# A change to a kernel

A Trainium2 kernel in raw Bass. Each change is traced through the code before it is run; then its result is given, and at the end why.

## The inputs

From the reference program:

~~~python
D_MODEL = 1024
BATCH = 1
SEQ = 512
DEPTH = 2
DEC_BATCH = 1
DEC_SEQ = 64
PAST_LEN = 128
CHUNK = 64
N_PAR_LAYERS = (DEPTH + 1) // 2
N_GM_LAYERS = DEPTH // 2
POOL_WINDOWS = (2, 4, 8, 16)
POOL_GROUPS = 4
POOL_GROUP_DIM = D_MODEL // 8
POOL_WIDTH = POOL_GROUPS * POOL_GROUP_DIM
POOL_STATE = max(POOL_WINDOWS) - 1
N_HEADS = 8
HEAD_DIM = D_MODEL // 16
N_KV_HEADS = 4
Q_PER_KV = N_HEADS // N_KV_HEADS
ATT_WIDTH = N_HEADS * HEAD_DIM
N_IDX_HEADS = 8
IDX_DIM = 64
TOPK_MAX = 256
Q_BLOCK = 128
ROPE_THETA = 500000.0
MIX_WIDTH = POOL_WIDTH + ATT_WIDTH
GM_CHUNK = 128
GM_HALF = D_MODEL
GM_GROUPS = 8
GM_GROUP_DIM = GM_HALF // GM_GROUPS
N_EXPERT_GROUPS = 4
EXPERTS_PER_GROUP = 8
N_EXPERTS = N_EXPERT_GROUPS * EXPERTS_PER_GROUP
TOPK_IN_GROUP = 2
D_EXPERT = D_MODEL // 4
MOE_BLOCK = 128
RMS_EPS = 1e-6
LN_EPS = 1e-5
kernel_name = "hybrid_pool_dsa_gmlp_hmoe_stream_step"
~~~

The reference program's inputs, by name, type and shape:

~~~text
x_prompt: float32 [1, 512, 1024]
x_sample: float32 [1, 64, 1024]
cache_k: float32 [1, 1, 128, 4, 64]
cache_v: float32 [1, 1, 128, 4, 64]
cache_idx_k: float32 [1, 1, 128, 64]
state_pool: float32 [1, 1, 15, 512]
norm_mix: float32 [2, 1024]
norm_ffn: float32 [2, 1024]
norm_final: float32 [1024]
par_w_in: float32 [1, 1024, 2120]
par_pool_w: float32 [1, 4, 128, 128]
par_pool_scale: float32 [1, 512]
par_w_out: float32 [1, 1024, 1024]
gm_w_in: float32 [1, 1024, 2048]
gm_ln_g: float32 [1, 1024]
gm_ln_b: float32 [1, 1024]
gm_ws: float32 [1, 8, 128, 128]
gm_bs: float32 [1, 8, 128]
gm_w_out: float32 [1, 1024, 1024]
moe_router_group: float32 [2, 1024, 4]
moe_router_expert: float32 [2, 1024, 32]
moe_w_gate: float32 [2, 32, 1024, 256]
moe_w_up: float32 [2, 32, 1024, 256]
moe_w_down: float32 [2, 32, 256, 1024]
~~~

## The kernel

This version passes the check below. Parts that the changes do not touch are left out, as marked.

~~~python
from contextlib import ExitStack
import numpy as np
import concourse.bass as bass
from concourse import mybir
F32 = mybir.dt.float32
F32R = mybir.dt.float32r
BF16 = mybir.dt.bfloat16
I32 = mybir.dt.int32
U32 = mybir.dt.uint32
ALU = mybir.AluOpType
ACT = mybir.ActivationFunctionType
AX = mybir.AxisListType
P = 128
D = 1024
C = D // P
# ... lines 16 to 18 left out
ROWS = [P] * (TP // P) + [TS]
T0 = [P * j for j in range(len(ROWS))]
NT = len(ROWS)
# ... lines 22 to 29 left out
NE, EG, NGRP = 32, 8, 4
FE = 256
BLK = 64
PAIRS = NE * BLK // P
MAIN = NE * BLK
NOV = 18
NPB = PAIRS + 1 + NOV // 2 + 1
STEPS = PAIRS + 1
# ... lines 38 to 40 left out
OVB = (NE + 2) * BLK
BIG = 1.0 * 2 ** 14
OOB = 1 << 15
# ... lines 44 to 52 left out
ROUND = 1.5 * 2.0 ** 29
CON = {}
_at = 0
for _name, _w in [("ident", P), ("cos", NT * 8), ("sin", NT * 8), ("tri", P), ("upper", P), ("ones", P),
                  ("iota", P), ("egrp", NE), ("base", NE), ("pick", NE), ("over", NE), ("iotak", NE), ("kept", NE), ("rcnt", NG * 16),
                  ("parts", 4 * NT)]:
# ... lines 59 to 61 left out
def constants():
# ... lines 63 to 78 left out
    put("iota", r)
    put("egrp", e // EG)
    put("base", e * BLK)
    put("pick", np.where(e < 6, -2.0, 0.01 * (e // 2)))
    put("over", (NE + e % 2 - 1) * BLK - e * BLK + BIG)
# ... lines 84 to 86 left out
    parts = np.zeros((P, 2, NT, 2), np.float32)
    for j in range(NT):
        for k in range(2):
            parts[:, 0, j, k], parts[:, 1, j, k] = 2 * T0[j] - OOB, 2 * r + k
    put("parts", parts.reshape(P, -1))
    return con
def build(nc, a, out):
    es = ExitStack()
    with es:
        sb = lambda name, shape, dt=F32: es.enter_context(nc.sbuf_tensor(name, shape, dt))
        sem = lambda name: es.enter_context(nc.semaphore(name))
        ps = [es.enter_context(nc.psum_tensor(f"bank{i}", [P, 512], F32)) for i in range(8)]
# ... lines 99 to 113 left out
        cbf = sb("cbf", [P, 2, P], BF16)
# ... lines 115 to 118 left out
        tab = sb("tab", [P, NPB, 2], I32)
        m8 = sb("m8", [P, 8])
        gates = sb("gates", [P, NT, 2])
        gix = sb("gix", [P, 2], I32)
        six = sb("six", [P, 2], I32)
        order_ = sb("order", [P, NE], I32)
        ovf = sb("ovf", [P, NOV + 2], I32)
        def c_(name, n=None):
            lo, hi = CON[name]
            v = con[:, lo:hi]
            return v.rearrange("p (a b) -> p a b", a=n) if n else v
        ident, cos, sin = c_("ident"), c_("cos", NT), c_("sin", NT)
        at = [0]
# ... lines 132 to 142 left out
        assert at[0] <= 8192
        at[0] = 8192
# ... lines 145 to 150 left out
        assert at[0] <= 24576
# ... lines 152 to 179 left out
        xT = mid[:, 2048:4096].rearrange("p (b c n) -> p b c n", b=2, c=C)
# ... lines 181 to 185 left out
        hTf = ring[:, 0:C * T].rearrange("p (c t) -> p c t", c=C)
        rounded = lambda name, shape, at: nc.alloc_sbuf_tensor_at(name, shape, F32R, offset=at)
        hTl = rounded("hT_low", [P, C, T], ring_at)
        hTh = rounded("hT_high", [P, C, T], hT_at)
        dwl = rounded("dw_low", [P, 2, C, 512], dw_at)
        high = [rounded(f"dw_high{i}", [P, C, 512], ring_at + 4 * lo) for i, lo in enumerate((4608, 8704))] * 3
        gTh = rounded("gated_high", [P, C, T], ring_at + 4 * 12800)
        gTl = rounded("gated_low", [P, C, T], ring_at + 4 * 17408)
        rq = mid[:, 2048:6144]
        rat = [0]
        def rcut(n, k=None):
# ... lines 197 to 214 stand in the diff
        most = rcut(2).unsqueeze(2)
        ret = rcut(2 * PAIRS).rearrange("p (h i) -> p h i", h=2)
        exc = rcut(NE)
        dlt = rcut(NE)
        slt = rcut(NT * NE, NT)
        slo = [rcut(NT * NE, NT) for _ in range(2)]
        slf = rcut(NT * 2, NT)
# ... lines 222 to 230 stand in the diff
        slhi = rcut(2 * 2 * NT).bitcast(I32).rearrange("p (h a) -> p h a", h=2)
        lim = lem[:, 0, 0:NE]
        mine, moved = lem[:, 1, 0:PAIRS], lem[:, 1, PAIRS:2 * PAIRS]
        now, had, gap = lem[:, 2, 0:1], lem[:, 2, 1:2], lem[:, 2, 2:3]
        shift, step_ = lem[:, 2, 4:6], lem[:, 3, 0:NE]
        colv = lem[:, 4, 0:PAIRS]
        by_half = lambda w: w.rearrange("p (i h) -> p h i", h=2)
        assert rat[0] <= 4096
        s_con, s_small, s_xl = sem("con_loaded"), sem("small_loaded"), [sem(f"x_loaded{j}") for j in range(NT)]
        s_cache, s_gain, s_wr = sem("cache_loaded"), sem("gain_loaded"), sem("router_loaded")
        s_dw, s_dwf = [sem(f"dense_loaded{b}") for b in range(2)], sem("dense_used")
# ... lines 242 to 260 left out
        s_lz, s_lg, s_m, s_cnt, s_slot = sem("logits_zeroed"), sem("logits"), sem("choices"), sem("counts"), sem("slots")
        s_dc, s_bf = sem("vector_chain"), sem("bf16_consts")
        s_ovf, s_nrm4 = sem("overflow_table"), sem("gate_exp_in")
        s_ge, s_gat = sem("gate_exp"), sem("gates")
        s_tab, s_tabc = sem("slots_inverted"), sem("slot_tab_written")
# ... lines 266 to 270 left out
        s_lg3, s_lgc, s_root4, s_xt1 = (sem("logits_of_three_tiles"), sem("three_tiles_logits_copied"), sem("last_root"),
# ... lines 272 to 281 left out
        s_xt, s_xte, s_gud = sem("x_turned"), sem("xT_copied"), sem("gate_up_done")
# ... lines 283 to 288 left out
        o_wgu, o_wd, o_xg, o_t, o_te, o_gu = ([sem(f"ov_{n}{l}") for l in L2] for n in
                                              ("gate_up_loaded", "down_loaded", "gathered", "turned", "xT", "gate_up"))
# ... lines 291 to 302 left out
        UNIT = {t: n for n, t in enumerate(t for t in tasks if t[0] not in ("turn", "index"))}
# ... lines 304 to 308 left out
        logit_bank = (ps[6], ps[4])
# ... lines 310 to 317 left out
        def _(sp):
# ... lines 319 to 344 left out
            def weights(w, l, e, dst, signal):
                sp.dma_start(dst, a[w][l, bass.ds(e, 1)].rearrange("e (p c) n -> p (e c) n", c=C)).then_inc(signal, 16)
# ... lines 347 to 350 left out
            def downs(l, es_, dst, signal):
                for k in range(2):
                    sp.dma_start(dst[:, k], a["moe_w_down"][l, bass.ds(es_[k], 1)]
                                 .rearrange("e (p c) n -> p (e c) n", c=2)).then_inc(signal, 16)
            def store_rows(n, l, tiles=range(NT)):
                for j in tiles:
                    sp.wait_ge(s_h, NT * n + j + 1)
                    sp.dma_start(h_rows[l][T0[j]:T0[j] + ROWS[j], :], row(n, j)[0:ROWS[j], :]).then_inc(s_hst[j % 2], 16)
            def experts(l):
# ... lines 360 to 382 left out
                npairs = sp.value_load(ovf[0:1, NOV + 1:NOV + 2], min_val=0, max_val=NOV // 2)
                with sp.If(npairs > 0):
                    with sp.Fori(0, npairs) as m:
                        sp.wait_ge(o_d[l], m + 1)
                        es_ = [sp.value_load(ovf[0:1, bass.ds(2 * m + k, 1)], min_val=0, max_val=NE - 1) for k in range(2)]
                        for k, e in enumerate(es_):
                            weights("moe_w_gate", l, e, wgu[0][:, k, 0], o_wga[l])
                        for k, e in enumerate(es_):
                            weights("moe_w_up", l, e, wgu[0][:, k, 1], o_wgu[l])
                        for k, e in enumerate(es_):
# ... lines 393 to 431 left out
            downs(0, (4, 5), wdn[2], s_wd[2])
            sp.wait_ge(s_rope, 2 * NT)
            for o, lo, w in ((2, OK_, 256), (3, OV, 256), (4, OKI, 64)):
                dst = out[o][0, 0] if o == 4 else out[o][0, 0].rearrange("t h d -> t (h d)")
                sp.dma_start(dst.rearrange("(j p) n -> p j n", p=P), R[:, 0:4, lo:lo + w]).then_inc(s_kvo, 16)
                dst = out[o + 4][0, 0] if o == 4 else out[o + 4][0, 0].rearrange("t h d -> t (h d)")
                sp.dma_start(dst, R[0:TS, 4, lo:lo + w]).then_inc(s_kvo, 16)
            store_rows(1, 0, range(0, 3))
            sp.wait_ge(s_pv, NU)
            downs(0, (2, 3), wdn[1], s_wd[1])
            store_rows(1, 0, range(3, 4))
# ... lines 443 to 450 stand in the diff
                sp.wait_ge(s_xg[b], 16)
            third_pair(0, 0)
            load_gain(2)
            experts(0)
            combine(0)
            dense(8)
            for b in range(2):
                sp.dma_start(*((lng, a["gm_ln_g"][0].partition_broadcast(P)) if b else
                               (lnb, a["gm_ln_b"][0].partition_broadcast(P)))).then_inc(s_gml, 16)
            sp.dma_start(wsr, a["gm_ws"][0].rearrange("g t s -> t g s")).then_inc(s_gml, 16)
            load_router(1)
# ... lines 462 to 464 left out
            sp.dma_start(gbT, a["gm_bs"][0].partition_broadcast(P)).then_inc(s_gbt, 16)
            dense(10)
            sp.wait_ge(s_ln, NT)
            sp.dma_start(out[10][0, 0], v[0:TS, 4, :]).then_inc(s_gvo, 16)
            dense(11)
            dense(12)
            gate_ups(1, (0, 1), 0, (0,))
            downs(1, (4, 5), wdn[2], s_wd[2])
            third_pair(1, 1)
            gate_ups(1, (0, 1), 0, (1,))
            store_rows(3, 1, range(0, 3))
# ... lines 476 to 483 stand in the diff
            third_pair(1, 0)
            downs(1, (2, 3), wdn[1], s_wd[1])
            load_gain(4)
            experts(1)
            combine(1)
            for j in range(NT):
                sp.wait_ge(s_h, 4 * NT + j + 1)
                dst = out[0][0, T0[j]:T0[j] + P, :] if j < 4 else out[1][0]
                sp.dma_start(dst, row(4, j)[0:ROWS[j], :]).then_inc(s_hst[j % 2], 16)
            sp.wait_ge(s_hst[0], 16 * 9)
            sp.wait_ge(s_hst[1], 16 * 6)
# ... lines 495 to 497 left out
        def _(pool):
            done = [0]
            def link(ins):
                done[0] += 1
                ins.then_inc(s_pc, 1)
                pool.wait_ge(s_pc, done[0])
# ... lines 504 to 513 left out
            for g in range(NG):
# ... lines 515 to 521 left out
                pool.tensor_tensor(dst[:, XP0:XP0 + 16], src[:, XP0:XP0 + 16], c_("rcnt", NG)[:, g, :], ALU.mult)
# ... lines 523 to 526 left out
            def carry(signal, to, before):
                pool.wait_ge(signal, before)
                pool.tensor_tensor(cell[:, to:to + 1], cell[:, 4:5], cell[:, 5:6], ALU.add).then_inc(signal, 1)
            def gather(l, n, b, signal):
                pool.indirect_dma_start(xg[:, b, :], None, h_rows[l], bass.IndirectOffsetOnAxis(ap=tab[:, n, 0:1], axis=0),
                                        bounds_check=T - 1, oob_is_err=False).then_inc(signal, 16)
            def scatter(l, i, b):
                pool.wait_ge(s_yea, i + 1 + STEPS * l)
                pool.wait_ge(s_yed, i + 1 + STEPS * l)
                pool.indirect_dma_start(y_rows[l], bass.IndirectOffsetOnAxis(ap=tab[:, COLUMN[i], 1:2], axis=0), yb[:, b, :], None,
                                        bounds_check=2 * T - 1, oob_is_err=False).then_inc(s_sc[b], 16)
            def weights_low(q):
                for k in range(2):
                    pool.wait_ge(s_hi, 2 * (q - 7) + k + 1)
                    part = dw[:, q % 2, 4 * k:4 * k + 4, :]
                    pool.tensor_tensor(dwl[:, q % 2, 4 * k:4 * k + 4, :], part, high[q - 7][:, 4 * k:4 * k + 4, :].bitcast(F32),
                                       ALU.subtract).then_inc(s_lo, 1)
            def hT_low(j, written, before):
                pool.wait_ge(written, before + j + 1)
# ... lines 546 to 552 stand in the diff
                pool.wait_ge(s_rt4, 2 * (l + 1))
                for b in range(2):
                    gather(l, b, b, s_xg[b])
                pool.wait_ge(s_tabk, l + 1)
                for i in range(STEPS):
                    b = i % 2
                    if i + 2 <= STEPS:
                        pool.wait_ge(s_xt, i + 1 + STEPS * l)
                        if i + 2 < STEPS:
                            gather(l, COLUMN[i + 2], b, s_xg[b])
                        else:
                            gather(l, STEPS, b, o_xg[l])
                    scatter(l, i, b)
                pool.wait_ge(s_ovf, l + 1)
                npairs = pool.value_load(ovf[0:1, NOV + 1:NOV + 2], min_val=0, max_val=NOV // 2)
                with pool.If(npairs > 0):
# ... lines 569 to 571 left out
                    with pool.Fori(0, npairs) as m:
                        pool.wait_ge(o_t[l], m + 1)
                        carry(o_cry[l], 2 * l + 1, 7 * m + 1)
                        pool.tensor_copy(gix[:, :], tab[:, bass.ds(m + STEPS + 1, 1), :].rearrange("p a v -> p (a v)")).then_inc(o_cry[l], 1)
# ... lines 576 to 580 left out
                        pool.tensor_copy(six[:, :], tab[:, bass.ds(m + STEPS, 1), :].rearrange("p a v -> p (a v)")).then_inc(o_cry[l], 1)
# ... lines 582 to 601 left out
        def _(act):
            def copy(dst, src, scale=1.0):
                return act.activation(dst, src, ACT.Copy, scale=scale)
            def split(q):
# ... lines 606 to 610 left out
                for k in range(2):
                    copy(high[q - 7][:, 4 * k:4 * k + 4, :], dw[:, q % 2, 4 * k:4 * k + 4, :]).then_inc(s_hi, 1)
            def turned(j, dsts, low=None, at=None):
                low = 2 * (j % 2) if low is None else low
                at = T0[j] if at is None else at
                for dst in dsts:
                    for k in range(2):
                        ins = copy(dst[:, 4 * k:4 * k + 4, at:at + ROWS[j]],
                                   ps[low + k][:, :].rearrange("p (c t) -> p c t", c=4)[:, :, 0:ROWS[j]])
                return ins
# ... lines 621 to 629 left out
            def hT_copy(n, j, low=None):
                act.wait_ge(s_tp, TURNS[n] + j + 1)
                if n in (1, 3):
                    turned(j, (hTn,), low, 0).then_inc(s_ht, 1)
                elif n == 2:
                    turned(j, (hTh,), low).then_inc(s_hth, 1)
                    turned(j, (hTf,), low).then_inc(s_ht, 1)
                else:
                    turned(j, (hT,), low).then_inc(s_ht, 1)
            def last_copy(l, hf):
                act.wait_ge(s_rt4, 2 * l + hf + 1)
                copy(hT4[:, 4 * hf:4 * hf + 4, :], ps[hf][:, :].rearrange("p (c t) -> p c t", c=4)[:, :, 0:TS]).then_inc(s_rc4, 1)
            def last_rows(l):
                act.wait_ge(s_root4, l + 1)
                copy(row(2 * l + 1, 4)[0:TS, :], row(2 * l + 1, 4)[0:TS, :], st[0:TS, 18:19]).then_inc(s_h, 1)
# ... lines 645 to 666 left out
            def proj_copy(q, j):
# ... lines 668 to 670 left out
                if ROWS[j] == P:
                    copy(R[:, j, order(q):order(q) + QC], acc[:, 0:QC]).then_inc(s_pev, 1)
                else:
                    h = QC // 2
                    copy(R[0:TS, j, order(q):order(q) + h], acc[0:TS, 0:h])
                    copy(R[0:TS, j, order(q) + h:order(q) + QC], acc[TS:P, 0:h]).then_inc(s_pev, 1)
            def heads_turned(j):
# ... lines 678 to 680 left out
                copy(qT[:, :, T0[j]:T0[j] + ROWS[j]], b0[:, :, 0:ROWS[j]], -SCALE)
                dst = kT[:, :, T0[j]:T0[j] + P] if j < 4 else kTs[:, :, PAST:PAST + TS]
                copy(dst, b1[:, :, 0:ROWS[j]]).then_inc(s_te, 1)
            for task in tasks:
                if task[0] == "proj":
                    proj_copy(task[1], task[2])
                elif task[0] == "pool":
# ... lines 688 to 691 left out
                    if m % 2 == 0:
                        copy(line[:, g, XP0:XP0 + HALF], acc[:, 0:HALF]).then_inc(s_pev, 1)
                    else:
                        copy(line[:, g, XP0 + HALF:XP0 + TP], acc[:, 0:TP - HALF])
                        copy(line[:, g, XS0:LINE], acc[:, TP - HALF:HALF]).then_inc(s_pev, 1)
                elif task[0] == "state":
# ... lines 698 to 700 left out
                    copy(pool_out[task[1]][0:HIST, :], unit_bank(n)[0:HIST, :]).then_inc(s_pev, 1)
                elif task[0] == "map":
# ... lines 703 to 706 left out
                    if g < NG:
                        copy(R[:, 0:4, OQI + P * g:OQI + P * (g + 1)], acc[:, :].rearrange("p (j t) -> p j t", j=4),
                             pscale[:, g:g + 1]).then_inc(s_pev, 1)
                    else:
                        for k in range(NG):
                            ins = copy(heads_in[4][k][:, 0:TS], acc[:, TS * k:TS * (k + 1)], pscale[:, k:k + 1])
                        ins.then_inc(s_pev, 1)
                elif task[0] == "turn":
# ... lines 715 to 721 left out
                    if i == 0:
                        copy(kiTs[:, 0:PAST], b0[:, 0, :])
                        copy(line[:, :, XS0 - HIST:XS0], ps[0][:, 128:192].rearrange("p (g n) -> p g n", g=4)[:, :, 0:HIST])
                        copy(kTs[:, :, 0:PAST], b1).then_inc(s_te, 1)
                    else:
                        j = i - 1
                        copy(qiT[:, :, T0[j]:T0[j] + ROWS[j]], b0[:, :, 0:ROWS[j]])
                        dst = kiT[:, T0[j]:T0[j] + P] if j < 4 else kiTs[:, PAST:PAST + TS]
                        copy(dst, b1[:, 0, 0:ROWS[j]]).then_inc(s_te, 1)
# ... lines 731 to 744 left out
            def probsT(u):
# ... lines 746 to 752 left out
                if b < 4:
                    copy(dst[:, 0:b + 1, :], src[:, 0:b + 1, :]).then_inc(s_pte, 1)
                else:
                    copy(dst[:, 0, 0:TS], src[:, 0, 0:TS])
                    copy(dst[0:TS, 1, 0:TS], src[0:TS, 1, 0:TS]).then_inc(s_pte, 1)
            def heads(g):
                b, k = g // NKV, g % NKV
                act.wait_ge(s_pv, 2 * g + 2)
                copy(heads_in[b][4 + k][:, 0:ROWS[b]], ps[4][:, 0:ROWS[b]]).then_inc(s_oe, 1)
# ... lines 762 to 776 left out
                    if g % 4 == 0:
                        square(1, j, 2 * j + 2)
                    elif g % 4 == 2:
                        hT_copy(1, j, 0)
            act.activation(eps[:, 2:3], eps[:, 0:1], ACT.Sqrt)
            square(1, 3, 8)
            hT_copy(1, 3, 2)
            last_copy(0, 0)
            square(1, 4, 10)
            last_copy(0, 1)
            last_rows(0)
            def experts(l):
# ... lines 789 to 801 stand in the diff
                        act.wait_ge(s_hh, i + STEPS * l)
                    act.activation(sg, ps[2 + b][:, 0:FE], ACT.Silu).then_inc(s_sg, 1)
                    if not last:
                        turned(i + 1, 1 - b, first and b == 0)
                    act.wait_ge(s_dd, i + 1 + STEPS * l)
# ... lines 807 to 814 stand in the diff
                    rest(2 * r, 0, r)
                    rest(2 * r + 1, 1, r)
                rest(STEPS - 1, 0, STEPS // 2, last=True)
                act.wait_ge(s_ovf, l + 1)
                npairs = act.value_load(ovf[0:1, NOV + 1:NOV + 2], min_val=0, max_val=NOV // 2)
                with act.If(npairs > 0):
                    with act.Fori(0, npairs) as m:
                        act.wait_ge(o_t[l], m + 1)
                        for k in range(2):
                            ins = copy(xT[:, 1, 4 * k:4 * k + 4, :], ps[k][:, :].rearrange("p (c t) -> p c t", c=4))
                        ins.then_inc(o_te[l], 1)
                        act.wait_ge(o_gu[l], m + 1)
# ... lines 827 to 829 left out
                        copy(yb[:, 1, 512:1024], ps[7][:, :]).then_inc(o_y[l], 1)
# ... lines 831 to 853 left out
            def gated_high(n):
                act.wait_ge(s_gu, n + 1)
                copy(gTh[:, n, :], ut[:, n % 2, :]).then_inc(s_gth, 1)
# ... lines 857 to 871 left out
        def _(dve):
            done = [0]
            def link(ins):
                done[0] += 1
                ins.then_inc(s_dc, 1)
                dve.wait_ge(s_dc, done[0])
# ... lines 878 to 895 left out
            def last_by_gain(n, hf):
                cols = slice(hf * 512, hf * 512 + 512)
# ... lines 898 to 902 left out
            def norm(n, first):
                first(0)
                dve.wait_ge(s_gain, 16 * (n + 1))
                for j in range(NT):
                    if j + 1 < NT:
                        first(j + 1)
                    norm_tile(n, j)
            def rope(j, lo, nh, dup, dst_n):
# ... lines 911 to 913 left out
                co = cos[0:r, j, :].unsqueeze(1).to_broadcast([r, nh, 8])
                si = sin[0:r, j, :].unsqueeze(1).to_broadcast([r, nh, 8])
# ... lines 916 to 926 left out
            dve.tensor_copy(cbf[:, 0, :], c_("upper"))
            dve.tensor_copy(cbf[:, 1, :], c_("ones")).then_inc(s_bf, 1)
            norm(0, lambda j: None)
            dve.wait_ge(s_cache, 64)
            dve.tensor_copy(kdc[:, 0, :].rearrange("p (b n) -> p b n", b=2), kic.unsqueeze(1).to_broadcast([P, 2, HD]))
            for g in range(NKV):
                ins = dve.tensor_copy(kdc[:, 1 + g, :].rearrange("p (b n) -> p b n", b=2),
                                      ckr[:, g * HD:(g + 1) * HD].unsqueeze(1).to_broadcast([P, 2, HD]))
            ins.then_inc(s_dup, 1)
            def index_rope(j):
                dve.wait_ge(s_pev, UNIT["proj", 1, j] + 1)
                rope(j, OQI, NIH + 1, (kdi[0:ROWS[j], j % 2, :].rearrange("p (b n) -> p b n", b=2),
                                       R[0:ROWS[j], j, OKI:OKI + HD].unsqueeze(1).to_broadcast([ROWS[j], 2, HD])), j + 1)
            def heads_rope(j):
# ... lines 941 to 944 left out
                rope(j, OQ, NH + NKV, (kd[0:r, j % 2].rearrange("p a (b n) -> p a b n", b=2),
                                       R[0:r, j, OK_:OK_ + 256].rearrange("p (a n) -> p a n", a=NKV).unsqueeze(2)
                                       .to_broadcast([r, NKV, 2, HD])), j + 6)
# ... lines 948 to 1011 left out
            def choose(lo, hi):
                n, t = hi - lo, slice(lo, hi)
                bc = lambda name: c_(name)[:, 0:NE].unsqueeze(1).to_broadcast([P, n, NE])
                lg4 = ls[:, t, 0:NGRP]
                link(dve.tensor_reduce(mg[:, t, :], lg4, AX.X, ALU.max))
                link(dve.tensor_tensor(lg4, lg4, mg[:, t, :].to_broadcast([P, n, NGRP]), ALU.subtract))
                link(dve.tensor_scalar(igp[:, t, :], lg4, 0.0, float(NGRP), ALU.is_lt, ALU.mult))
                link(dve.tensor_tensor(igp[:, t, :], igp[:, t, :], c_("iota")[:, 0:NGRP].unsqueeze(1).to_broadcast([P, n, NGRP]), ALU.add))
                link(dve.tensor_reduce(igf[:, t, :], igp[:, t, :], AX.X, ALU.min))
                link(dve.tensor_tensor(lem[:, t, :], bc("egrp"), igf[:, t, :].to_broadcast([P, n, NE]), ALU.not_equal))
                link(dve.scalar_tensor_tensor(lem[:, t, :], lem[:, t, :], NEG, ls[:, t, 4:36], ALU.mult, ALU.add))
                for j in range(lo, hi):
                    ins = dve.max(me[:, j, :], lem[:, j, :])
                link(ins)
                for j in range(lo, hi):
                    ins = dve.max_index(ie[:, j, :].bitcast(U32), me[:, j, :], lem[:, j, :])
# ... lines 1028 to 1030 left out
                for k in range(2):
                    ins = dve.tensor_tensor(oh[k][:, t, :], bc("iota"), ief[:, t, k:k + 1].to_broadcast([P, n, NE]), ALU.is_equal)
                link(ins)
            def choose_early(l):
                dve.wait_ge(s_lg3, l + 1)
                dve.memset(nov[:, 0:1], 0.0)
                dve.memset(val[:, :, PAIRS:PAIRS + 1], 1.0)
                dve.tensor_copy(ls[:, 0:3, :], logit_bank[l][:, 0:108].rearrange("p (j n) -> p j n", j=3)).then_inc(s_lgc, 1)
                dve.wait_ge(s_lgc, l + 1)
                choose(0, 3)
                dve.tensor_tensor(mbf[:, 0:3, :], oh[0][:, 0:3, :], oh[1][:, 0:3, :], ALU.add)
# ... lines 1042 to 1079 left out
                    if n == 2 * NT - 1:
                        last_by_gain(3, 1)
                    if hf:
                        norm_tile(2 * k + 1, j)
                    if n == 2 * NT - 2:
                        last_by_gain(3, 0)
                        choose_early(1)
            def route(l):
                bc = lambda name: c_(name)[:, 0:NE].unsqueeze(1).to_broadcast([P, NT, NE])
                dve.wait_ge(s_lg, l + 1)
                dve.tensor_copy(ls[:, 3, :], logit_bank[l][:, 108:144])
                link(dve.tensor_scalar(ls[:, 4, :], logit_bank[l][:, 144:180], st[:, 18:19], None, ALU.mult))
# ... lines 1092 to 1102 stand in the diff
                dve.scalar_tensor_tensor(by_half(lim), ret, -BIG, by_half(c_("over")), ALU.mult, ALU.add)
# ... lines 1104 to 1110 stand in the diff
                for k in range(2):
                    ins = dve.tensor_tensor(slo[k], slt, oh[k], ALU.mult)
                link(ins)
                for k in range(2):
                    ins = dve.tensor_reduce(slf[:, :, k:k + 1], slo[k], AX.X, ALU.add)
                link(ins)
                slot_i = slf.rearrange("p j k -> p (j k)")
                link(dve.tensor_copy(slhi[:, 0], slot_i))
                dve.tensor_scalar(slhi[:, 1], slhi[:, 0], P - 1, None, ALU.bitwise_and)
                link(dve.tensor_scalar(slhi[:, 0], slhi[:, 0], 7, None, ALU.logical_shift_right))
                link(dve.tensor_copy(slh, slhi))
                dve.tensor_tensor(ohl, c_("iota").unsqueeze(1).to_broadcast([P, 2 * NT, P]),
                                  slh[:, 1].unsqueeze(2).to_broadcast([P, 2 * NT, P]), ALU.is_equal)
                link(dve.tensor_tensor(ohh, c_("iota")[:, 0:NPB].unsqueeze(1).to_broadcast([P, 2 * NT, NPB]),
                                       slh[:, 0].unsqueeze(2).to_broadcast([P, 2 * NT, NPB]), ALU.is_equal))
                parts = c_("parts", 2)
# ... lines 1127 to 1135 stand in the diff
                link(dve.tensor_tensor(by_half(step_), by_half(step_), shift.unsqueeze(2).to_broadcast([P, 2, PAIRS]), ALU.mult))
                dve.tensor_tensor(order_[:, :], step_, c_("iota")[:, 0:NE], ALU.add).then_inc(s_ord, 1)
                colp = ps[5][:, 192:192 + PAIRS]
                for h in range(2):
                    ins = dve.tensor_copy(mine[64 * h:64 * h + 64, :], ret[64 * h:64 * h + 64, h, :])
                link(ins)
                link(dve.tensor_tensor(moved, mine, colp, ALU.mult))
                dve.tensor_reduce(had, mine, AX.X, ALU.add)
                link(dve.tensor_reduce(now, moved, AX.X, ALU.add))
# ... lines 1145 to 1151 stand in the diff
                link(dve.tensor_scalar(inc, inc, -float(OVB - BLK), 1.0 / BLK, ALU.add, ALU.mult))
                link(dve.tensor_tensor(ov1, c_("iota")[:, 0:NOV].unsqueeze(2).to_broadcast([P, NOV, NE]), inc.unsqueeze(1).to_broadcast([P, NOV, NE]), ALU.is_ge))
                link(dve.tensor_reduce(ov2[:, 0:NOV].unsqueeze(2), ov1, AX.X, ALU.add))
                link(dve.tensor_scalar(ov2[:, 0:NOV], ov2[:, 0:NOV], float(NE - 1), None, ALU.min))
                link(dve.tensor_copy(ov2[:, NOV:NOV + 1], inc[:, NE - 1:NE]))
                link(dve.tensor_scalar(ov2[:, NOV + 1:NOV + 2], inc[:, NE - 1:NE], 1.0, None, ALU.add))
                link(dve.tensor_copy(ovf[:, :], ov2))
                dve.tensor_scalar(ovf[:, NOV + 1:NOV + 2], ovf[:, NOV + 1:NOV + 2], 1, None, ALU.logical_shift_right).then_inc(s_ovf, 1)
                dve.wait_ge(s_ge, l + 1)
                link(dve.tensor_reduce(gdf[:, :, 0:1], gex, AX.X, ALU.add))
                link(dve.tensor_scalar(gdf[:, :, 1:2], gsm[:, :, 1:2], 1.0, None, ALU.add))
# ... lines 1163 to 1171 stand in the diff
                    if not (first and b == 0):
                        dve.wait_ge(s_ht2, i + STEPS * l)
                    dve.tensor_tensor(hh, sg, ps[2 + b][:, FE:2 * FE], ALU.mult).then_inc(s_hh, 1)
                    dve.wait_ge(s_ht2, i + 1 + STEPS * l)
                    if not first:
                        dve.wait_ge(s_dd, i - 1 + STEPS * l)
                    dve.tensor_copy(hhT[:, b], ps[4][:, 0:256].rearrange("p (c n) -> p c n", c=2)).then_inc(s_hte, 1)
                    dve.wait_ge(s_dd, i + 1 + STEPS * l)
                    if not first:
                        dve.wait_ge(s_sc[b], 16 * g + 16 * FILLED[b] * l)
                    dve.tensor_copy(yb[:, b, 0:512], ps[6][:, :]).then_inc(s_yed, 1)
# ... lines 1183 to 1189 left out
                npairs = dve.value_load(ovf[0:1, NOV + 1:NOV + 2], min_val=0, max_val=NOV // 2)
# ... lines 1191 to 1222 left out
            for k in range(2):
                ins = dve.tensor_tensor(wsm[:, 4 * k:4 * k + 4, :], ps[k][:, :].rearrange("p (g n) -> p g n", g=4),
                                        c_("tri").unsqueeze(1).to_broadcast([P, 4, P]), ALU.mult)
# ... lines 1226 to 1247 left out
            def gate(n):
# ... lines 1249 to 1253 left out
                dve.tensor_tensor(um[:, 0:TP].rearrange("p (j t) -> p j t", j=4), ps[lo][:, :].rearrange("p (j t) -> p j t", j=4),
                                  gbT[:, n, :].unsqueeze(1).to_broadcast([P, 4, P]), ALU.add)
# ... lines 1256 to 1268 left out
        def _(pe):
# ... lines 1270 to 1285 left out
            def split_product(acc, q, j, hi, lo, ready=None, between=None):
                cols = slice(T0[j], T0[j] + ROWS[j])
                for c in range(C):
# ... lines 1289 to 1292 left out
                    for n, (left, right) in enumerate(((hi, high[q - 7]), (hi, dwl[:, q % 2]), (lo, high[q - 7]))):
# ... lines 1294 to 1296 left out
            def late_low_product(acc, q, j, hi, lo, between):
                cols = slice(T0[j], T0[j] + ROWS[j])
                pe.wait_ge(s_hth, j + 1)
                for c in range(C):
                    if c == C // 2:
                        between()
                    for n, right in enumerate((high[q - 7], dwl[:, q % 2])):
# ... lines 1304 to 1308 left out
            def plain_steps(bank, q, j, w, left, signal, n):
                r = ROWS[j]
                for c in range(C):
# ... lines 1312 to 1315 left out
                    if c == C - 1:
                        ins.then_inc(signal, 1)
                        if j == NT - 1:
                            pe.wait_ge(signal, n + 1)
# ... lines 1320 to 1414 left out
            def logits(l, i):
# ... lines 1416 to 1420 left out
                for c in range(C):
                    ins = pe.matmul(logit_bank[l][0:r, 36 * i:36 * i + 36], hTn[:, c, 0:r], wr[:, c, :],
# ... lines 1423 to 1432 left out
            def last_logits(l, hf):
                pe.wait_ge(s_rc4, 2 * l + hf + 1)
                for c in range(4 * hf, 4 * hf + 4):
                    ins = pe.matmul(logit_bank[l][0:TS, 144:180], hT4[:, c, :], wr[:, c, :], start=(c == 0), stop=(c == C - 1))
# ... lines 1437 to 1460 left out
            def probs_turn(g):
# ... lines 1462 to 1468 left out
                for u in (2 * g, 2 * g + 1):
                    pe.wait_ge(s_pr, u + 1)
                    for c, (k, _) in enumerate(chunks(b)):
                        ins = turn(ps[u % 2][0:k, c * P:c * P + r], sm[0:r, u % 4, c * P:c * P + k], r)
                    ins.then_inc(s_ptp, 1)
            def values(g):
# ... lines 1475 to 1482 left out
                for c, (k, vals) in enumerate(ch):
# ... lines 1484 to 1553 left out
                        pe.wait_ge(s_ops, 10 * k + n + 1)
                        pe.nop().then_inc(s_dwf, 1)
                    if NT + 1 < n < 2 * NT - 1:
                        logits(k, j - 2)
                    if NT < n < 2 * NT - 1:
                        norm_turn(2 * k + 1, j - 1)
                last_tiles(k)
            def route(l):
                pe.wait_ge(s_m, l + 1)
                pe.wait_ge(s_bf, 1)
                for j in range(NT):
# ... lines 1565 to 1576 stand in the diff
                        ins = pe.matmul(ps[5][:, 192:192 + NPB], ohl[0:r, i, :], sval[0:r, h, i],
                                        start=(i == 0 and h == 0), stop=(i == 2 * NT - 1 and h == 1))
                ins.then_inc(s_tab, 1)
            def experts(l):
                def turn_rows(b):
                    for c in range(C):
                        ins = turn(ps[c // 4][:, (c % 4) * P:(c % 4 + 1) * P], xg[:, b, c:D:C], P)
                    return ins
                def up(b, w, first=False, up_landed=None, over=False):
                    for i in range(2):
                        if up_landed and i:
                            pe.wait_ge(*up_landed)
                        for c in range(C):
                            if first and i == 0 and c == C // 2:
                                pe.wait_ge(s_xt1, l + 1)
                            for k in range(2):
                                ins = pe.matmul(ps[2 + b][64 * k:64 * k + 64, FE * i:FE * i + FE],
                                                xT[:, b, c, 64 * k:64 * k + 64], w[:, k, i, c, :], start=(c == 0), stop=(c == C - 1))
# ... lines 1595 to 1608 left out
                def turned(i, b, g, first=False):
                    pe.wait_ge(s_xg[b], 16 * g + 16 * FILLED[b] * l)
                    if not first:
                        pe.wait_ge(s_xte, i + STEPS * l)
                    turn_rows(b).then_inc(s_xt, 1)
                def pair(i, b, g, w, gw, first=False, last=False):
                    landed = 32 * gw + 32 * FILLS[w] * l
                    pe.wait_ge(s_wga[w], landed)
                    pe.wait_ge(s_xte, i + 1 + STEPS * l)
                    if not first:
                        pe.wait_ge(s_hh, i - 1 + STEPS * l)
                    up(b, wgu[w], first and b == 0, (s_wgu[w], landed)).then_inc(s_gud, 1)
                    if not last:
                        turned(i + 1, 1 - b, g + b)
                    pe.wait_ge(s_hh, i + 1 + STEPS * l)
                    if not (first and b == 0):
                        pe.wait_ge(s_hte, i + STEPS * l)
                    turn_hidden().then_inc(s_ht2, 1)
                    pe.wait_ge(s_wd[w], 32 * gw + 32 * FILLS[w] * l)
                    pe.wait_ge(s_hte, i + 1 + STEPS * l)
                    if not (first and b == 0):
                        pe.wait_ge(s_yea, i + STEPS * l)
# ... lines 1631 to 1636 stand in the diff
                pair(3, 1, 2, 0, 2)
                pair(4, 0, 3, 1, 2)
                pair(5, 1, 3, 2, 2)
                with pe.Fori(3, AFTER // 2) as r:
                    pair(2 * r, 0, r + 1, 0, r)
                    pair(2 * r + 1, 1, r + 1, 1, r)
                pair(AFTER, 0, AFTER // 2 + 1, 1, AFTER // 2 - 1)
                for i in range(AFTER + 1, STEPS):
                    if i == STEPS - 1:
                        pe.wait_ge(s_dd, STEPS - 1 + STEPS * l)
                        pe.nop().then_inc(o_d[l], 1)
                    pair(i, i % 2, i // 2 + 1, (i - 1) % 2, (i - 1) // 2, last=i == STEPS - 1)
                pe.wait_ge(s_ovf, l + 1)
                npairs = pe.value_load(ovf[0:1, NOV + 1:NOV + 2], min_val=0, max_val=NOV // 2)
# ... lines 1651 to 1689 left out
            def u_in(n):
                q, cols = 9 + n // 4, slice(n % 4 * P, (n % 4 + 1) * P)
# ... lines 1692 to 1694 left out
                for c in range(C):
                    for i, (w, rows) in enumerate(((high[q - 7], hTh), (dwl[:, q % 2], hTh), (high[q - 7], hTl))):
                        for k in range(2):
                            ins = pe.matmul(ps[u_bank(n) + k][:, 0:HALF], w[:, c, cols], rows[:, c, k * HALF:(k + 1) * HALF],
# ... lines 1699 to 1730 left out
def kernel(**inputs):
# ... lines 1732 to 1740 left out
    outs = [nc.dram_tensor(f"out_{i}", shape, F32, kind="ExternalOutput").ap() for i, shape in enumerate(_OUTS)]
# ... lines 1742 to 1744 left out
~~~

## The check

Each version is built for the chip and then run in the instruction-level simulator with its race detector on. The run must end, and the outputs must be finite and agree with the reference within bounds. A version can fail by a data race, a semaphore race, a deadlock, NaN or inf, wrong values, a read of memory that it has not written, or a refusal by the build. The simulator fills memory that was never written with NaN and refuses most reads of bytes that still belong to an earlier tile. The race detector takes semaphore waits and drains, with what follows from them, as order. Queue order serves between TensorE's matmuls and transposes, except in the row-tile case below; on another engine it does not order a compute instruction's write after an earlier compute instruction's read, whatever the distance. It also counts as data races, when nothing orders them, two engines on one PSUM bank and 32-partition quadrant, reads included; two matmuls from different row tiles of one tiling mode into one bank and quadrant; and two Pool instructions in which different Q7 cores both read or both write the same 16 partitions, the cores being counted from each operand's start partition. A wait on an engine's compute instruction covers its earlier compute instructions. Most reads of SBUF or PSUM bytes last written under another tensor's name are refused, padding included.

## Change 1, to the kernel above

~~~diff
--- before.py
+++ after.py
@@ -197,18 +197,22 @@
             w = rq[:, rat[0]:rat[0] + n]
             rat[0] += n
             return w.rearrange("p (j n) -> p j n", j=k) if k else w
-        ls = rcut(NT * 36, NT)
+        qoh = rcut(NT * 4 * BLK // 2).bitcast(BF16).rearrange("p (j e r) -> p j e r", j=NT, e=4)
+        qval = rcut(16).bitcast(BF16)[:, 0:NT * 6].rearrange("p (j q v) -> p j q v", j=NT, q=2)
+        qm = rcut(NT * 4, NT)
+        qrank = rcut(NT * 4, NT)
         igp = rcut(NT * NGRP, NT)
         mg = rcut(NT, NT)
         igf = rcut(NT, NT)
-        lem = rcut(NT * NE, NT)
         me = rcut(NT * 8, NT)
         ie = rcut(NT * 8, NT)
+        assert rat[0] <= C * P
+        rat[0] = C * P
+        ls = rcut(NT * 36, NT)
+        lem = rcut(NT * NE, NT)
         ief = rcut(NT * 2, NT)
         oh = [rcut(NT * NE, NT) for _ in range(2)]
         mbf = rcut(NT * NE // 2).bitcast(BF16).rearrange("p (j n) -> p j n", j=NT)
-        cnt = rcut(NE)
-        cnti = rcut(NE).bitcast(I32)
         nov = rcut(NE + 1)
         inc = rcut(NE)
         val = rcut(2 * (PAIRS + 1)).rearrange("p (h i) -> p h i", h=2)
@@ -222,9 +226,10 @@
         gex = rcut(NT * 4, NT)
         gsm = rcut(NT * 2, NT)
         gdf = rcut(NT * 2, NT)
-        ov1 = rcut(NOV * NE, NOV)
         ov2 = rcut(NOV + 2)
-        ohl = rcut(NT * P).bitcast(BF16).rearrange("p (a n) -> p a n", a=2 * NT)
+        first_or_ov = rcut(NT * P)
+        ohl = first_or_ov.bitcast(BF16).rearrange("p (a n) -> p a n", a=2 * NT)
+        ov1 = first_or_ov[:, 0:NOV * NE].rearrange("p (j n) -> p j n", j=NOV)
         ohh = rcut(2 * NT * NPB, 2 * NT)
         sval = rcut(2 * NT * NPB).bitcast(BF16).rearrange("p (h a q) -> p h a q", h=2, a=2 * NT)
         slh = rcut(2 * 2 * NT).rearrange("p (h a) -> p h a", h=2)
@@ -443,8 +448,8 @@
             sp.wait_ge(s_ops, 2 * NT)
             sp.wait_ge(s_kvo, 16 * 6)
             downs(0, (0, 1), wdn[0], s_wd[0])
+            store_rows(1, 0, range(4, NT))
             gate_ups(0, (2, 3), 1, (0,))
-            store_rows(1, 0, range(4, NT))
             gate_ups(0, (2, 3), 1, (1,))
             third_pair(0, 1)
             for b in range(2):
@@ -476,8 +481,8 @@
             sp.wait_ge(s_dwf, 13)
             downs(1, (0, 1), wdn[0], s_wd[0])
             store_rows(3, 1, range(3, 4))
+            store_rows(3, 1, range(4, NT))
             gate_ups(1, (2, 3), 1, (0,))
-            store_rows(3, 1, range(4, NT))
             gate_ups(1, (2, 3), 1, (1,))
             for b in range(2):
                 sp.wait_ge(s_xg[b], 16 * FILLED[b] + 16)
@@ -546,7 +551,7 @@
                 cols = slice(T0[j], T0[j] + ROWS[j])
                 pool.tensor_tensor(hTl[:, :, cols], hTf[:, :, cols], hTh[:, :, cols].bitcast(F32), ALU.subtract).then_inc(s_hl, 1)
             for l in range(2):
-                pool.wait_ge(s_tabc, l + 1)
+                pool.wait_ge(s_tabc, 2 * l + 1)
                 for b in range(2):
                     pool.wait_ge(s_hst[b], 16 * ((3 - b) * (l + 1)))
                 pool.wait_ge(s_tp, (2 * NT - 1) * (l + 1))
@@ -789,13 +794,19 @@
                 act.wait_ge(s_nrm4, l + 1)
                 act.activation(gex[:, :, :], ls[:, :, 0:4], ACT.Exp)
                 act.activation(gsm[:, :, 1:2], gdf[:, :, 0:1], ACT.Exp).then_inc(s_ge, 1)
-                def turned(i, b, first=False, halves=2):
+                def turned(i, b, first=False):
                     act.wait_ge(s_xt, i + 1 + STEPS * l)
-                    if not first:
+                    if first:
+                        act.wait_ge(s_gat, l + 1)
+                    else:
                         act.wait_ge(s_gud, i - 1 + STEPS * l)
-                    for k in range(halves):
+                    for k in range(2):
                         ins = copy(xT[:, b, 4 * k:4 * k + 4, :], ps[k][:, :].rearrange("p (c t) -> p c t", c=4))
                     ins.then_inc(s_xte, 1)
+                def first_turned():
+                    act.wait_ge(s_xt, 1 + STEPS * l)
+                    for k, signal in enumerate((s_xte, s_xt1)):
+                        copy(xT[:, 0, 4 * k:4 * k + 4, :], ps[k][:, :].rearrange("p (c t) -> p c t", c=4)).then_inc(signal, 1)
                 def rest(i, b, g, first=False, last=False):
                     act.wait_ge(s_gud, i + 1 + STEPS * l)
                     if not (first and b == 0):
@@ -807,8 +818,7 @@
                     if not first:
                         act.wait_ge(s_sc[b], 16 * g + 16 * FILLED[b] * l)
                     copy(yb[:, b, 512:1024], ps[7][:, :]).then_inc(s_yea, 1)
-                act.wait_ge(s_gat, l + 1)
-                turned(0, 0, True, 1)
+                first_turned()
                 rest(0, 0, 0, True)
                 rest(1, 1, 0, True)
                 with act.Fori(1, STEPS // 2) as r:
@@ -1092,11 +1102,28 @@
                 choose(3, NT)
                 dve.nop().then_inc(s_nrm4, 1)
                 dve.tensor_tensor(mbf[:, 3:NT, :], oh[0][:, 3:NT, :], oh[1][:, 3:NT, :], ALU.add).then_inc(s_m, 1)
-                dve.wait_ge(s_cnt, l + 1)
+                parts = c_("parts", 2).rearrange("p h (j k) -> p h j k", j=NT)
+                dve.tensor_tensor(qm, oh[0][:, :, 0:4], oh[1][:, :, 0:4], ALU.add)
+                dve.tensor_copy(qval[:, :, :, 0], parts[:, 0])
+                link(dve.tensor_tensor(qval[:, :, :, 1:3], oh[1][:, :, 0:4].rearrange("p j (q i) -> p j q i", q=2),
+                                       parts[:, 1, :, 0:1].unsqueeze(2).to_broadcast([P, NT, 2, 2]), ALU.add))
+                dve.wait_ge(s_cnt, 2 * l + 1)
+                pp = ps[5][:, 0:160].rearrange("p (j n) -> p j n", j=NT)
+                link(dve.scalar_tensor_tensor(qrank, pp[:, :, 0:4], 1.0, qm, ALU.add, ALU.mult))
+                dve.tensor_tensor(qoh, c_("iota")[:, 1:BLK + 1].unsqueeze(1).unsqueeze(1).to_broadcast([P, NT, 4, BLK]),
+                                  qrank.unsqueeze(3).to_broadcast([P, NT, 4, BLK]), ALU.is_equal).then_inc(s_slot, 1)
+                dve.wait_ge(s_cnt, 2 * l + 2)
                 link(dve.tensor_scalar(nov[:, 1:NE + 1], ps[5][:, 160:192], -0.5 * (BLK + 1), ROUND, ALU.add, ALU.add))
                 link(dve.tensor_scalar(nov[:, 1:NE + 1], nov[:, 1:NE + 1], -ROUND, 0.0, ALU.add, ALU.max))
                 novh = by_half(nov[:, 1:NE + 1])
                 link(dve.scalar_tensor_tensor(val[:, :, 0:PAIRS], novh, float(BLK), by_half(c_("pick")), ALU.is_equal, ALU.add))
+                dve.wait_ge(s_tab, 2 * l + 1)
+                found = ps[7][:, 0:6].rearrange("p (q v) -> p q v", q=2)
+                for h in range(2):
+                    rows = slice(64 * h, 64 * h + 64)
+                    ins = dve.scalar_tensor_tensor(tab[rows, 0:2, 1], found[rows, :, 0], float(OOB), found[rows, :, 1 + h], ALU.add, ALU.add)
+                link(ins)
+                dve.tensor_scalar(tab[:, 0:2, 0], tab[:, 0:2, 1], 1, None, ALU.logical_shift_right).then_inc(s_tabc, 1)
                 link(dve.tensor_reduce(most, val, AX.X, ALU.max))
                 link(dve.tensor_tensor(ret, val[:, :, 0:PAIRS], most.to_broadcast([P, 2, PAIRS]), ALU.is_ge))
                 link(dve.scalar_tensor_tensor(novh, ret, -float(BLK), novh, ALU.mult, ALU.add))
@@ -1104,7 +1131,6 @@
                 link(dve.tensor_tensor_scan(exc, c_("ones")[:, 0:NE], nov[:, 0:NE], float(OVB - BLK), ALU.mult, ALU.add))
                 link(dve.tensor_tensor(dlt, exc, c_("base"), ALU.subtract))
                 link(dve.tensor_tensor(dlt, dlt, lim, ALU.min))
-                pp = ps[5][:, 0:160].rearrange("p (j n) -> p j n", j=NT)
                 link(dve.scalar_tensor_tensor(slt, pp, float(BLK), dlt.unsqueeze(1).to_broadcast([P, NT, NE]), ALU.is_ge, ALU.mult))
                 link(dve.tensor_tensor(slt, slt, pp, ALU.add))
                 link(dve.tensor_tensor(slt, slt, bc("base"), ALU.add))
@@ -1127,9 +1153,9 @@
                 for h in range(2):
                     ins = dve.tensor_tensor(sval[:, h], ohh, parts[:, h].unsqueeze(2).to_broadcast([P, 2 * NT, NPB]), ALU.mult)
                 ins.then_inc(s_slot, 1)
-                dve.wait_ge(s_tab, l + 1)
-                link(dve.tensor_scalar(tab[:, :, 1], ps[5][:, 192:192 + NPB], float(OOB), None, ALU.add))
-                dve.tensor_scalar(tab[:, :, 0], tab[:, :, 1], 1, None, ALU.logical_shift_right).then_inc(s_tabc, 1)
+                dve.wait_ge(s_tab, 2 * l + 2)
+                link(dve.tensor_scalar(tab[:, 2:NPB, 1], ps[5][:, 194:192 + NPB], float(OOB), None, ALU.add))
+                dve.tensor_scalar(tab[:, 2:NPB, 0], tab[:, 2:NPB, 1], 1, None, ALU.logical_shift_right).then_inc(s_tabc, 1)
                 link(dve.tensor_tensor(by_half(step_), ret, by_half(c_("iotak")), ALU.mult))
                 link(dve.tensor_reduce(shift.unsqueeze(2), by_half(step_), AX.X, ALU.add))
                 link(dve.tensor_tensor(by_half(step_), by_half(c_("kept")), ret, ALU.subtract))
@@ -1145,7 +1171,7 @@
                 dve.scalar_tensor_tensor(gap, colp[:, KEPT // 2:KEPT // 2 + 1], had, now, ALU.mult, ALU.subtract)
                 link(dve.scalar_tensor_tensor(moved, c_("iota")[:, 0:PAIRS], float(KEPT // 2), mine, ALU.is_equal, ALU.subtract))
                 link(dve.scalar_tensor_tensor(colv, moved, gap, colp, ALU.mult, ALU.subtract))
-                dve.wait_ge(s_tabc, l + 1)
+                dve.wait_ge(s_tabc, 2 * l + 2)
                 link(dve.tensor_scalar(tab[:, 3:PAIRS, 1], colv[:, 3:PAIRS], -1.0, float(OOB), ALU.mult, ALU.add))
                 dve.tensor_scalar(tab[:, 3:PAIRS, 0], tab[:, 3:PAIRS, 1], 1, None, ALU.logical_shift_right).then_inc(s_tabk, 1)
                 link(dve.tensor_tensor(inc, exc, nov[:, 1:NE + 1], ALU.add))
@@ -1163,9 +1189,6 @@
                 link(dve.tensor_tensor(gdf[:, :, 0:1], gdf[:, :, 0:1], gdf[:, :, 1:2], ALU.mult))
                 link(dve.reciprocal(gates[:, :, 0:1], gdf[:, :, 0:1]))
                 dve.tensor_tensor(gates[:, :, 1:2], gates[:, :, 0:1], gsm[:, :, 1:2], ALU.mult).then_inc(s_gat, 1)
-                dve.wait_ge(s_gat, l + 1)
-                dve.wait_ge(s_xt, 1 + STEPS * l)
-                dve.tensor_copy(xT[:, 0, 4:8, :], ps[1][:, :].rearrange("p (c t) -> p c t", c=4)).then_inc(s_xt1, 1)
             def experts(l):
                 def pair(i, b, g, first=False):
                     dve.wait_ge(s_sg, i + 1 + STEPS * l)
@@ -1565,12 +1588,21 @@
                     for i in range(j + 1):
                         k, r = ROWS[i], ROWS[j]
                         w = cbf[0:k, 0, 0:r] if i == j else cbf[0:k, 1, 0:r]
-                        pe.matmul(ps[5][0:r, NE * j:NE * j + NE], w, mbf[0:k, i, :], start=(i == 0), stop=(i == j))
+                        ins = pe.matmul(ps[5][0:r, NE * j:NE * j + NE], w, mbf[0:k, i, :], start=(i == 0), stop=(i == j))
+                ins.then_inc(s_cnt, 1)
                 for i in range(NT):
                     ins = pe.matmul(ps[5][:, 160:192], cbf[0:ROWS[i], 1, :], mbf[0:ROWS[i], i, :],
                                     start=(i == 0), stop=(i == NT - 1))
                 ins.then_inc(s_cnt, 1)
-                pe.wait_ge(s_slot, l + 1)
+                pe.wait_ge(s_slot, 2 * l + 1)
+                for q in range(2):
+                    for j in range(NT):
+                        r = ROWS[j]
+                        ins = pe.matmul(ps[7][:, 3 * q:3 * q + 3], qoh[0:r, j, 2 * q:2 * q + 2, :].rearrange("p e r -> p (e r)"),
+                                        qval[0:r, j, q, :], start=(j == 0), stop=(j == NT - 1))
+                ins.then_inc(s_tab, 1)
+            def whole_table(l):
+                pe.wait_ge(s_slot, 2 * l + 2)
                 for i in range(2 * NT):
                     for h in range(2):
                         r = ROWS[i // 2]
@@ -1631,6 +1663,7 @@
                         pe.wait_ge(s_yed, i + STEPS * l)
                     down(b, wdn[w]).then_inc(s_dd, 1)
                 turned(0, 0, 1, True)
+                whole_table(l)
                 pair(0, 0, 1, 0, 1, first=True)
                 pair(1, 1, 1, 1, 1, first=True)
                 pair(2, 0, 2, 2, 1)
~~~

### Trace

1. The diff, hunk by hunk.
 - Scratch `rq` is re-cut. New `qoh`, `qval`, `qm`, `qrank` come first, `rat[0]` is set to `C * P` = 1024, and `ls` and `lem` follow. `cnt` and `cnti` go.
 - `ov1` now shares columns with `ohl` inside `first_or_ov`.
 - SP: the last-tile `store_rows` moves ahead of one `gate_ups`, in both layers.
 - Pool: the first gathers wait `s_tabc` at `2 * l + 1`.
 - Act: `first_turned` copies both halves of xT block 0; the `s_gat` wait moves to the later `turned(1, 1, True)`.
 - DVE `route`: a quick path writes `tab[:, 0:2]` from `ps[7][:, 0:6]`. Counts of `s_cnt`, `s_slot`, `s_tab`, `s_tabc` double. DVE's xT copy goes.
 - PE: `s_cnt` rises twice, quick matmuls go into `ps[7]`, and `whole_table` runs after `turned(0, 0, 1, True)`.

2. Space. NT = 5, BLK = 64. `qoh` 5·4·32 = 640, `qval` 16 (32 bf16, 30 used), `qm` and `qrank` 20 each: 696. `igp` 20, `mg` 5, `igf` 5, `me` 40, `ie` 40: 806 ≤ 1024. `rq` starts at mid 2048, and xT is mid 2048:4096 with b=0 at 2048:3072. So columns 0:1024 of `rq` are exactly xT block 0, and `ls` onward overlaps block 1.
 Total after 1024: `ls` 180, `lem` 160, `ief` 10, `oh` 320, `mbf` 80, `nov` 33, `inc` 32. `PAIRS` = 16, `val` 34: 849. `most` 2, `ret` 32, `exc` 32, `dlt` 32, `slt` 160, `slo` 320, `slf` 10: 1437. `gex` 20, `gsm` 10, `gdf` 10, `ov2` 20, `first_or_ov` 640, `ohh` 10·NPB with NPB = 16+1+9+1 = 27 is 270, `sval` 270, `slh` 20, `slhi` 20: 2717. With 1024 that is 3741 ≤ 4096 (a few left-out names may exist).
 `ov1` needs 18·32 = 576 ≤ 640.

3. Does xT block 0 get written while its scratch is live? Act's `first_turned` waits only `s_xt` ≥ 1 + 17·l. That follows PE's `turned(0, 0, 1, True)`, which waits `s_xg[0]`; the gather waits `s_tabc` ≥ 2l+1, DVE's quick increment. DVE writes `qoh` and reads `qrank` before it; `igp`, `mg`, `igf`, `me`, `ie` were used in `choose`, also earlier. PE's reads of `qoh` and `qval` precede `s_tab`, which DVE awaited.
 What of later use of `me`? The gate inputs go to `gdf` (left-out lines, probably in `choose`). `me` differences in `choose` or before `s_nrm4` are earlier than `s_tabc`. After `s_ge`, the printed lines read `gex`, `gsm`, `gdf`. These lie in block 1 or beyond: closed for block 0.

4. Block 1: xT columns 1024:2048 hold `ls`, `lem`, `oh`, `ret` and so on. `turned(1, 1, True)` waits `s_gat` ≥ l+1, incremented by DVE's last instruction of `route`. It covers DVE's reads and writes. Act's own reads of `ls` in the `Exp` finish before `s_ge`, which DVE awaited. PE reads of `mbf`, `ohl`, `sval` end before `s_tab` 2l+2, awaited too.
 The call itself: `turned(i + 1, 1 - b, first and b == 0)` in `rest(0, 0, 0, True)` passes first=True, so `s_gat` is waited. In `rest(1, 1, 0, True)` first is False, so `s_gud` ≥ 1 + 17l.

5. Could the new `s_gat` place deadlock? Act waits `s_gud` 1, then `Silu`, then `s_xt` 2, then `s_gat`. DVE reaches `s_gat` after `s_tab` 2l+2, from PE `whole_table`, which precedes `pair(0)`. `whole_table` needs `s_slot` 2l+2 from DVE, which needs nothing from Act save `s_ge`, given earlier. PE's `turned(0, ...)` before `whole_table` needs `s_xg[0]`, needing Pool after `s_tabc` 2l+1, `s_hst`, `s_tp`, `s_rt4`. `s_hst[b]` rests on SP's stores; those now stand before `gate_ups(0, (2, 3), 1, (0,))`. `s_rt4` is from PE before `route`. No cycle is seen.

6. SP `s_hst` counts. `s_hst[j % 2]` per store is order independent of `gate_ups`; the earlier position only issues sooner. `store_rows(1, 0, range(4, NT))` waits `s_h` ≥ 5+4+1 = 10, from `last_rows(0)`: `s_root4`. Before that move SP issued `gate_ups(0, (2, 3), 1, (0,))` first; nothing on the path to `last_rows` loads those weights.

7. Pool's other waits: `s_tabk` ≥ l+1 guards columns beyond the first two. DVE's `tab[:, 3:PAIRS]` is written after `s_tabc` 2l+2. `gather(l, COLUMN[i + 2], ...)` comes after `s_tabk`. `COLUMN[0]` and `[1]` are 0 and 1 by the first gathers. Scatter 0 reads `tab[:, 0, 1]`; fine after `s_tabc` 2l+1. DVE's later whole-table write is now `2:NPB`, disjoint from the gather's reads. In layer 1, DVE writes `tab[:, 0:2]` after the layer-0 scatters, ordered by the combine's waits through to `s_lg`.

8. Semaphore sums. `s_cnt`: PE twice per layer; DVE waits 2l+1 and 2l+2. `s_slot`: DVE twice; PE waits likewise. `s_tab`: 2l+1, 2l+2. `s_tabc`: 2l+1, 2l+2. `s_xte`: `first_turned` gives one, so block 0's first copy raises `s_xte` once and its second `s_xt1` once per layer. PE waits `s_xte` ≥ 1 + 17l in `pair(0)`, and `s_xt1` at c = 4, both now from Act. `pair(0)` calls `turned(1, 1, ...)` in PE, which waits `s_xte` ≥ 1 before overwriting `ps[0]` and `ps[1]`. `ps[1]` is read by Act's second copy, signalled by `s_xt1`, but PE has passed `s_xt1` inside `up(first)` beforehand: closed.

9. PSUM banks. Quick matmul writes `ps[7][:, 0:6]`. Who used bank 7 before? In layer 0, printed users of bank 7 are Act's yb copy (later). Layer 1: `s_yea` of layer 0, long past. Bank 7 as an earlier accumulator lies on left-out lines; `logit_bank` is 6 and 4, not 7. DVE reads `found` after `s_tab`. The next write of `ps[7]` is `down` of pair 0, which waits `s_hte` ≥ 1, from a DVE instruction after `route`.
 Bank 5: `s_cnt` first increment comes after the `pp` matmuls, but the 160:192 matmuls follow in the same `ps[5]` on PE. DVE wakes at `s_cnt` ≥ 2l+1 and reads `pp[:, :, 0:4]`, a part of `ps[5][:, 0:160]`, all four quadrants. Is that PE write of `ps[5][:, 160:192]` ordered against the DVE read? PE issues five more matmuls after the increment with no wait, and DVE waits only the first count. Both touch bank 5, quadrants 0 to 3.

10. Following it: PE order is `ins.then_inc(s_cnt, 1)` on the j=4 matmul, then `for i in range(NT): ... pe.matmul(ps[5][:, 160:192], ...)`, then the second increment. DVE: `dve.wait_ge(s_cnt, 2 * l + 1)`, then `scalar_tensor_tensor(qrank, pp[:, :, 0:4], ...)`. The DVE wait on 2l+2 comes only after `qoh`. PE's next wait, `s_slot` 2l+1, stands behind the five matmuls. So nothing orders them. The Trainium skill's PSUM page says a TensorE write and a VectorE read of one bank and quadrant at once collide even at disjoint columns, and the check counts it as a race. This holds on every schedule for a detector working from order.

11. Remaining places. `pp` rows for j=4 read partitions 64 to 127 that the r=64 matmul never wrote in columns 128:160; the former whole `pp` read did likewise, and earlier bank contents on left-out lines decide it. `qm` for those rows multiplies them, and PE reads only `0:r`. The `tab` write takes `found[rows, :, 0]` and `found[rows, :, 1 + h]`, two inputs from PSUM in one VectorE instruction. The same skill page says the second PSUM tensor input reads as zeros on the chip with no error; that is a second fault, either refused by the build or a wrong value.

12. Weighing. Two faults stand. The two-PSUM-input `scalar_tensor_tensor` breaks a rule that the skill states as silent zeros rather than a refusal, so a builder check is uncertain; if the build accepts it, the bank-5 overlap is met first, before `found` is read. The forecast is a data race in `ps[5]` between PE's column-sum matmuls and DVE's `qrank` read, with a refusal of the double PSUM read as the rival.

Verdict before the run: it fails with a data race (chance of passing: 4 in 100).

### Result

The version was refused by the build.

~~~text
AssertionError: scalar_tensor_tensor: in0 and in1 cannot both be in PSUM; an instruction reads at most one non-scalar input from PSUM (copy one to SBUF first)
  line 1775, in kernel: build(nc, args, outs)
  line 881, in build: @block.vector
  line 1232, in _: route(0)
  line 1124, in route: ins = dve.scalar_tensor_tensor(tab[rows, 0:2, 1], found[rows, :, 0], float(OOB), found[rows, :, 1 + h], ALU.add, ALU.add)
~~~

## Trying a fix

Step 11 found this fault: line 1124 takes `found[rows, :, 0]` and `found[rows, :, 1 + h]`, both views of `ps[7]`, as in0 and in1, hence the build's refusal. The repair tried here is an SBUF copy of the six columns. Step 10's bank-5 race stands behind it and is closed too, by waiting for both `s_cnt` increments.

~~~diff
--- before.py
+++ after.py
@@ -207,4 +207,5 @@
         me = rcut(NT * 8, NT)
         ie = rcut(NT * 8, NT)
+        qfound = rcut(6, 2)
         assert rat[0] <= C * P
         rat[0] = C * P
@@ -1108,10 +1109,9 @@
                 link(dve.tensor_tensor(qval[:, :, :, 1:3], oh[1][:, :, 0:4].rearrange("p j (q i) -> p j q i", q=2),
                                        parts[:, 1, :, 0:1].unsqueeze(2).to_broadcast([P, NT, 2, 2]), ALU.add))
-                dve.wait_ge(s_cnt, 2 * l + 1)
+                dve.wait_ge(s_cnt, 2 * (l + 1))
                 pp = ps[5][:, 0:160].rearrange("p (j n) -> p j n", j=NT)
                 link(dve.scalar_tensor_tensor(qrank, pp[:, :, 0:4], 1.0, qm, ALU.add, ALU.mult))
                 dve.tensor_tensor(qoh, c_("iota")[:, 1:BLK + 1].unsqueeze(1).unsqueeze(1).to_broadcast([P, NT, 4, BLK]),
                                   qrank.unsqueeze(3).to_broadcast([P, NT, 4, BLK]), ALU.is_equal).then_inc(s_slot, 1)
-                dve.wait_ge(s_cnt, 2 * l + 2)
                 link(dve.tensor_scalar(nov[:, 1:NE + 1], ps[5][:, 160:192], -0.5 * (BLK + 1), ROUND, ALU.add, ALU.add))
                 link(dve.tensor_scalar(nov[:, 1:NE + 1], nov[:, 1:NE + 1], -ROUND, 0.0, ALU.add, ALU.max))
@@ -1119,8 +1119,8 @@
                 link(dve.scalar_tensor_tensor(val[:, :, 0:PAIRS], novh, float(BLK), by_half(c_("pick")), ALU.is_equal, ALU.add))
                 dve.wait_ge(s_tab, 2 * l + 1)
-                found = ps[7][:, 0:6].rearrange("p (q v) -> p q v", q=2)
+                link(dve.tensor_copy(qfound, ps[7][:, 0:6].rearrange("p (q v) -> p q v", q=2)))
                 for h in range(2):
                     rows = slice(64 * h, 64 * h + 64)
-                    ins = dve.scalar_tensor_tensor(tab[rows, 0:2, 1], found[rows, :, 0], float(OOB), found[rows, :, 1 + h], ALU.add, ALU.add)
+                    ins = dve.scalar_tensor_tensor(tab[rows, 0:2, 1], qfound[rows, :, 0], float(OOB), qfound[rows, :, 1 + h], ALU.add, ALU.add)
                 link(ins)
                 dve.tensor_scalar(tab[:, 0:2, 0], tab[:, 0:2, 1], 1, None, ALU.logical_shift_right).then_inc(s_tabc, 1)
~~~

Both inputs now lie in SBUF, and `link` orders the copy before them. The first part of the scratch grows from 806 to 812 of 1024 columns, and its last read precedes `s_tabc`, so the later write of xT block 0 stays ordered. Waiting for both counts puts the column-sum matmuls before `qrank`. What remains is the re-cut scratch: `ls` and its followers now lie 1024 columns in, possibly over something still live on left-out lines. A pass is more likely than not. Chance of passing: 70 in 100.

The patched version passed the check.

The run confirms that one SBUF copy removes the refusal and that the version with both edits passes the check; it was not run on a chip. The patch cures the fault. No run had the SBUF copy without the `s_cnt` edit, so the bank-5 race is not shown by a message. That edit gives up the overlap of the `qrank` and `qoh` work with the five column-sum matmuls and leaves PE's first `s_cnt` increment without a wait of its own. The forecast's doubt about live scratch was a guess at left-out lines.

## Why change 1 failed

The rule that decides is the builder's assertion that an instruction may read at most one non-scalar input from PSUM; the Trainium skill's PSUM page sets the same limit for a VectorE instruction. Before the change all columns of `tab` were first written from one accumulated matmul product that already held the whole sum, so the DVE line took one PSUM input, `ps[5][:, 192:192 + NPB]`, and an immediate.

On a chip. The build refuses this version, so no program exists and nothing reaches a chip.

The trace in hindsight. Step 11 found the deciding line and the rule, but left open whether the build would refuse it. Step 12 then ranked the refusal below the race: "if the build accepts it, the bank-5 overlap is met first". A build check comes before any simulated access, so a plain breach of an operand rule should have ranked first. Step 12 took the silent zeros on the skill page as a reason to doubt a builder check.

Steps 9 and 10 traced a second fault, which the refusal kept from being reached. No run shows it: the patched version waits for both `s_cnt` increments before the `qrank` read, so it lacks that overlap.

To carry over. When a new VectorE instruction other than `max_index` or `match_replace` takes two tensor inputs, trace each back to its memory; if both are views of PSUM, forecast a refusal by the build before any race found in the same change.
